# A change to a kernel

A Trainium2 kernel in raw Bass. Each change is traced through the code before it is run; then its result is given, and at the end why.

## The inputs

From the reference program:

~~~python
D_MODEL = 1024
BATCH = 1
SEQ = 256
DEPTH = 2
N_GROUPS = 4
MIX_HEADS = 4
HEAD_DIM = D_MODEL // (N_GROUPS * MIX_HEADS)
GROUP_WIDTH = MIX_HEADS * HEAD_DIM
MIX_WIDTH = N_GROUPS * GROUP_WIDTH
Q_BLOCK = 128
MLSTM_CHUNK = 64
MLSTM_CONV = 4
NSA_CMP_BLOCK = 32
NSA_CMP_STRIDE = 16
NSA_SEL_BLOCK = 64
NSA_N_SEL = 16
NSA_WINDOW = 512
NUM_BUCKETS = 32
MAX_DISTANCE = 128
D_FF = 2816
N_EXPERTS = 8
TOP_K = 2
D_FF_EXPERT = 3584
MOE_ROW_BLOCK = 128
NORM_EPS = 1e-6
MASK_VALUE = 1e30
N_DENSE = (DEPTH + 1) // 2
N_MOE = DEPTH // 2
IN_WIDTHS = (2 * GROUP_WIDTH, GROUP_WIDTH, GROUP_WIDTH, 2 * MIX_HEADS,
             GROUP_WIDTH, GROUP_WIDTH, GROUP_WIDTH, MIX_HEADS,
             GROUP_WIDTH, GROUP_WIDTH, GROUP_WIDTH,
             GROUP_WIDTH, 6 * HEAD_DIM, 3 * MIX_HEADS)
IN_WIDTH = sum(IN_WIDTHS)
kernel_name = "hybrid_parallel_heads_mlstm_fox_sb_nsa_moe"
~~~

The reference program's inputs, by name, type and shape:

~~~text
x: float32 [1, 256, 1024]
c: float32 [1, 1024]
rel_bias: float32 [32, 4]
ada_w: float32 [2, 1024, 6144]
ada_b: float32 [2, 6144]
norm1_g: float32 [2, 1024]
norm2_g: float32 [2, 1024]
w_in: float32 [2, 1024, 3224]
w_out: float32 [2, 1024, 1024]
mlstm_conv_w: float32 [2, 4, 512]
mlstm_gate_b: float32 [2, 8]
mlstm_out_g: float32 [2, 256]
fox_f_b: float32 [2, 4]
fox_q_g: float32 [2, 64]
fox_k_g: float32 [2, 64]
nsa_q_g: float32 [2, 64]
nsa_k_g: float32 [2, 3, 64]
nsa_cmp_pos: float32 [2, 32, 64]
nsa_cmp_wk: float32 [2, 2048, 64]
nsa_cmp_wv: float32 [2, 2048, 64]
nsa_gate_b: float32 [2, 12]
ffn_wg: float32 [1, 1024, 2816]
ffn_wu: float32 [1, 1024, 2816]
ffn_wd: float32 [1, 2816, 1024]
moe_router_w: float32 [1, 1024, 8]
moe_router_b: float32 [1, 8]
moe_wg: float32 [1, 8, 1024, 3584]
moe_wu: float32 [1, 8, 1024, 3584]
moe_wd: float32 [1, 8, 3584, 1024]
~~~

## The kernel

This version passes the check below. Parts that the changes do not touch are left out, as marked.

~~~python
from contextlib import ExitStack
import concourse.bass as bass
from concourse import mybir
F32 = mybir.dt.float32
U32 = mybir.dt.uint32
ALU = mybir.AluOpType
ACT = mybir.ActivationFunctionType
AX = mybir.AxisListType
D = 1024
KC = D // 128
TT = 2
S = 256
DEPTH = 2
H = 4
DH = 64
W_IN = 3224
D_FF = 2816
N_EXP = 8
# ... lines 19 to 23 left out
BLK = 128
# ... lines 25 to 45 left out
WIN = ((0, 512), (512, 512), (1032, 512), (1544, 256), (1804, 512), (2316, 512), (2828, 384))
FF_UNITS = tuple((384 * u, 384 if u < 6 else 512) for u in range(7))
FE_UNITS = tuple((512 * u, 512) for u in range(7))
# ... lines 49 to 53 left out
PAIRS_OF_K = ((6, 7), (0, 1), (2, 3), (4, 5))
def count(kinds, i):
    return sum(k in kinds for k, _ in HEADS[:i + 1])
# ... lines 57 to 72 left out
        for part in parts or (None,):
# ... lines 74 to 206 left out
    for half, tt in ((0, 0), (1, 0), (0, 1), (1, 1)):
# ... lines 208 to 220 left out
FILLED = [sum(n % PRE == s for n in range(len(SEQ))) if s < PRE else 0 for s in range(RING)]
FREED = FILLED[:PRE] + [1]
assert LOADS % RING == 0
class Step:
    def __init__(self, w, tile, y, loads, rounds, first, last, begin, end):
        self.w, self.tile, self.y, self.loads, self.rounds = w, tile, y, loads, rounds
        self.first, self.last, self.begin, self.end = first, last, begin, end
        self.slots = [n % (PRE if rounds is None else RING) for n in loads]
def dense_steps():
    return [Step(w, tt, 2 * tt, [AT[(0, "ffn", 3 * u + p)] for p in range(3)], None, tt == 0, tt == TT - 1, u == 0, u == 6)
            for u, (_, w) in enumerate(FF_UNITS) for tt in range(TT)]
def expert_steps(rounds):
    return [Step(w, 0, 0, [3 * u + p for p in range(3)], rounds, True, True, u == 0, u == 6)
            for u, (_, w) in enumerate(FE_UNITS)]
TEAMS = (((0, 0, 96), (1, 96, 128)), ((2, 0, 128),), ((3, 0, 96), (4, 96, 128)), ((5, 0, 128),), ((6, 0, 64), (7, 64, 128)))
SLOT_RANK, SLOT_CAP = (2, 7, 0, 3, 6, 1, 4, 5), (96, 32, 128, 96, 32, 128, 64, 64)
SPANS = ((0, 2), (1024, 2), (2048, 2), (3072, 1))
class Stage:
# ... lines 239 to 254 stand in the diff
        for m in st.members:
            st.load[part, piece, m] = len(MOE_LOADS)
            MOE_LOADS.append((st, part, piece, m))
    for j in range(len(STAGES) + 1):
        if j < len(STAGES):
            for part in range(2):
                for piece in range(STAGES[j].units):
                    add(STAGES[j], part, piece)
        if j:
            for unit in range(STAGES[j - 1].units):
                add(STAGES[j - 1], 2, unit)
_list_loads()
assert len(MOE_LOADS) == LOADS * N_EXP
class Ordered:
    def __init__(self, eng, own):
        self.eng, self.own, self.n, self.base = eng, own, {}, {}
    def __call__(self, ins, sem=None):
        sem = self.own if sem is None else sem
# ... lines 273 to 275 left out
        self.eng.wait_ge(sem, self.n[key] + self.base.get(key, 0))
    def also(self, sem):
        self.n[id(sem)] = self.n.get(id(sem), 0) + 1
        self.eng.sem_inc(sem, 1)
def program(nc, t, out):
    ctx = ExitStack()
    with ctx:
        def sb(name, shape, dt=F32):
# ... lines 284 to 289 left out
        xn = sb("x_norm", [128, TT, D])
# ... lines 291 to 294 left out
        bias = sb("rel_bias_tiles", [128, H, 384])
        biasc = sb("rel_bias_cmp", [128, TT * H, NCMP])
        table = sb("table", [32, H])
        onehot, future = (hT[0:p, 2 * k:2 * k + 2, :].rearrange("p a n -> p (a n)") for k, p in enumerate((32, H)))
# ... lines 299 to 301 left out
        acc = sb("ada_acc", [128, 2, 512])
        modc = sb("mod_cols", [128, 48])
        scaleA = sb("mod_scale", [128, 2, KC])
        gate = sb("gate_rows", [128, 2, D])
# ... lines 306 to 358 left out
        at = [0]
        def listed(*shape):
            n = shape[-1]
            a = pf[:, at[0]:at[0] + (n if len(shape) == 1 else shape[0] * n)]
            at[0] += a.shape[-1]
            return a if len(shape) == 1 else a.rearrange("p (t n) -> p t n", t=shape[0])
        lg, top8, topf, tw = listed(TT, N_EXP), listed(TT, 8), listed(TT, 8), listed(TT, 4)
        wts = listed(TT, N_EXP + 2)
        picked = listed(TT, N_EXP)
        rank = listed(TT, N_EXP + 2)
# ... lines 369 to 374 left out
        slots = sb("team_slots", [128, 2 * N_EXP])
        slot_rank, slot_cap = slots[:, 0:N_EXP], slots[:, N_EXP:2 * N_EXP]
# ... lines 377 to 385 stand in the diff
        def cst(name, p=128):
            a, w = CONST[name]
            return const[0:p, a:a + w]
# ... lines 389 to 391 left out
        ident, ones = cst("ident"), cst("ones")
        ones_all, minus_all = (cst(n).to_broadcast([128, 128]) for n in ("ones", "minus_ones"))
# ... lines 394 to 407 left out
        vec_seq = sem("vec_seq")
# ... lines 409 to 469 left out
        mixT_vec = sem("mixT_vec")
        wout_done = sem("wout_done")
# ... lines 472 to 478 stand in the diff
        rank_done = sem("rank_done")
        counts_done = sem("counts_done")
# ... lines 481 to 504 left out
        def down_done(eng, st, unit):
            n = st.load[2, unit, st.members[-1]]
            eng.wait_ge(ring_free[n % RING], FREED[n % RING] + n // RING + 1)
        def step_loaded(eng, st, part):
            if st.rounds is None:
                loaded(eng, st.loads[part])
            else:
                slot = st.slots[part]
                eng.wait_ge(ring_full[slot], st.rounds * 16 + 16 * (FILLED[slot] + st.loads[part] // RING + 1))
# ... lines 514 to 521 left out
        def _(sp):
            for dst, src in ((ccol[:, :], "c_cols"), (table[:, :], "rel_bias"), (onehot, "onehot"), (future, "future"), (const[:, :], "const")):
                sp.dma_start(dst, t[src]).then_inc(const_in, 16)
            sp.dma_start(par[:, :, :], t["par"].rearrange("l p n -> p l n")).then_inc(const_in, 16)
            def put(n, dst, src):
                if n >= PRE:
                    sp.wait_ge(ring_free[slot_of(n)], n // PRE)
                sp.dma_start(dst, src).then_inc(ring_full[slot_of(n)], 16)
# ... lines 530 to 535 left out
            def side_loads(l):
                sp.dma_start(gate[:, 0, :], t["ada_b"][l:l + 1, 2 * D:3 * D].to_broadcast([128, D])).then_inc(layer_in, 16)
# ... lines 538 to 545 left out
            for n, (l, kind, c) in enumerate(SEQ):
# ... lines 547 to 560 left out
                if kind == "ffn":
                    c0, w = FF_UNITS[c // 3]
                    sp.wait_ge(ring_free[slot_of(n)], n // PRE)
                    swiglu_load(slot_of(n), t[("ffn_wg", "ffn_wu", "ffn_wd")[c % 3]][0], c0, w, c % 3).then_inc(ring_full[slot_of(n)], 16)
                    continue
                c0, w = WIN[c] if kind == "win" else (512 * c, 512)
# ... lines 567 to 570 left out
            def expert_load(n, e, u, j, base):
                c0, w = FE_UNITS[u]
# ... lines 573 to 575 left out
                swiglu_load(slot, experts[j][bass.ds(e * rows, rows), :], c0, w, j).then_inc(ring_full[slot], 16)
# ... lines 577 to 609 left out
        def _(pool):
# ... lines 611 to 618 left out
        def _(act):
# ... lines 620 to 626 left out
            def norm(l, which):
# ... lines 628 to 637 left out
                if n == 0:
                    act.wait_ge(rel_ready, 1)
                    act.dma_start(scratch.ap(), relrow[:, :]).then_inc(rel_saved, 16)
                    act.dma_start(gate[:, 1, :], t["ada_b"][0:1, 5 * D:6 * D].to_broadcast([128, D])).then_inc(gate2_in, 16)
                if n == 2:
                    act.dma_start(gate[:, 1, :], t["ada_b"][1:2, 5 * D:6 * D].to_broadcast([128, D])).then_inc(gate2_in, 16)
# ... lines 644 to 648 left out
            def mixer(l):
# ... lines 650 to 699 left out
                def softplus(i):
                    e = probs[i % 2]
                    act.wait_ge(head_scores, NH * l + i + 1)
                    act.wait_ge(head_second, N_B * l + count(BKINDS, i - 2))
# ... lines 704 to 709 left out
                def head_exps(i):
                    kind, h = HEADS[i]
                    e = probs[i % 2]
                    act.wait_ge(head_shift, N_P * l + count(PKINDS, i))
# ... lines 714 to 730 left out
            def swiglu(f, steps, base, do):
                for j in range(len(steps) + 1):
# ... lines 733 to 740 left out
                    if j:
                        w = steps[j - 1].w
                        act.wait_ge(f["T"], base + j)
# ... lines 744 to 746 left out
            def gathered_in(f, ks, n, count, do, into=0, bank=2):
                act.wait_ge(f["gathered"], count)
                for k in ks:
                    do(act.activation(xT[into][:, k, 0:n], ps[bank][:, n * (k % 4):n * (k % 4) + n], ACT.Identity,
                                      scale=scaleA[:, 1, k:k + 1], bias=modc[:, 24 + k:25 + k]), f["in_act"] if k == ks[-1] else None)
            epsb = small[:, 63:64]
            dump = fT[:, :, :].rearrange("p k n -> p (k n)")
            def relative_bias():
                act.wait_ge(rel_saved, 16)
                sc = scratch.ap()
                for h in range(H):
                    for col, w, at in ((0, 128, 128), (128, 256, 0)):
                        src = bass.AP(sc.tensor, h * 512 + at, [[1, 128], [1, w]])
                        act.dma_start(bias[:, h, col:col + w], src).then_inc(bias_in, 16)
# ... lines 761 to 768 left out
            mixer(1)
            norm(1, 1)
            act.wait_ge(router_shift, 1)
# ... lines 772 to 777 stand in the diff
                before = [b for b in STAGES[:j] if unit < b.units]
                if before:
                    down_done(act, before[-1], unit)
                do(act.activation(hbT[:, unit, :], ps[6][:, :], ACT.Copy), moe["T_evac"])
            def sigmoid(j, unit):
                st = STAGES[j]
                act.wait_ge(moe["g"], st.at + unit + 1)
                if unit == st.units - 1:
                    for m in st.members:
                        act.sem_inc(ring_free[moe_slot(st, 0, st.units - 1, m)], 1)
                if j and unit == 0:
                    act.wait_ge(moe["h"], st.at)
                do(act.activation(hsigs[unit], ps[(4, 2)[unit]][:, :], ACT.Tanh, scale=0.5), moe["tanh"])
            for j in range(len(STAGES) + 1):
                if j:
                    turned_in(j - 1, 0)
                if j < len(STAGES):
                    for unit in range(STAGES[j].units):
# ... lines 796 to 805 stand in the diff
                with act.Fori(0, OVER) as i:
                    with act.If(i < n_over):
                        doe = Ordered(act, over["act_seq"])
                        doe.base = {id(over["act_seq"]): i * 3, id(over["tanh"]): i * 7, id(over["T_evac"]): i * 7,
                                    id(over["in_act"]): i}
                        gathered_in(over, range(4), BLK, i + 1, doe)
                        swiglu(over, expert_steps(0), i * 7, doe)
                        act.sem_inc(over["act_left"], 1)
                        assert doe.n[id(over["act_seq"])] == 3
        @block.tensor
        def _(pe):
            mm = nc.tensor.matmul
# ... lines 818 to 849 left out
            def mixer(l):
# ... lines 851 to 860 left out
                def proj(n, part):
# ... lines 862 to 874 left out
                    ks = range(KC) if part is None else range(4 * part, 4 * part + 4)
# ... lines 876 to 882 left out
                    else:
                        tt, c0 = (g - 1, 128) if c == 6 else (g, 0)
# ... lines 885 to 906 left out
                def fox_transposes(a):
                    if a == 0:
                        pe.wait_ge(fox_norm, l + 1)
                        pe.wait_ge(head_shift, N_P * l + count(PKINDS, HEADS.index(("mlstm", H - 1))))
# ... lines 911 to 918 left out
                def first(i):
# ... lines 920 to 924 left out
                    elif j >= 0:
                        pe.wait_ge(head_pT, N_P * l + count(PKINDS, j))
# ... lines 927 to 931 left out
                    elif kind == "mlstm":
                        pe.wait_ge(head_shift, N_P * l + count(PKINDS, i - 1))
# ... lines 934 to 960 left out
                def second(i):
# ... lines 962 to 972 left out
                    else:
                        pe.wait_ge(head_exp, N_P * l + count(PKINDS, i))
# ... lines 975 to 977 left out
                def third(i):
# ... lines 979 to 982 left out
                    else:
                        pe.wait_ge(head_pT, N_P * l + count(PKINDS, i))
                    if h == 0:
# ... lines 986 to 989 left out
                        pe.wait_ge(proj_evac, NG * l + 1 + NTH[{"mlstm": (1, 1), "fox": (3, 1), "stick": (5, 1)}.get(kind, (6, 2))])
# ... lines 991 to 1026 left out
                def compressed_scores():
                    pe.wait_ge(kv_T_evac, l + 1)
                    for tt in range(TT):
                        for h in range(H):
                            c0 = 16 * (2 * tt + h // 2)
# ... lines 1032 to 1079 left out
            def swiglu(f, steps, base, after=lambda j: None):
                def up(j, part):
# ... lines 1082 to 1090 left out
                    last.then_inc(f["gu"[part]], 1)
                def turn(j):
# ... lines 1093 to 1095 left out
                    last.then_inc(f["T"], 1)
                def down(j):
# ... lines 1098 to 1101 left out
                    pe.wait_ge(f["T_evac"], base + j + 1)
                    for half in range(2):
                        for q in range(nf):
                            last = mm(ps[st.y + half][:, :], hbT[:, j % 2, 128 * q:128 * q + 128],
                                      down_at(st.slots[2], st.w)[:, q, 512 * half:512 * half + 512],
                                      start=st.begin and q == 0, stop=st.end and q == nf - 1)
                        if f is ffn and st.end and half == 0:
                            last.then_inc(f["y_0"], 1)
# ... lines 1110 to 1114 left out
                for j in range(len(steps) + 1):
# ... lines 1116 to 1121 left out
                    if j < len(steps):
                        up(j, 1)
                    if j:
# ... lines 1125 to 1136 stand in the diff
                    pe.wait_ge(f["turn_evac"], turns)
                per_bank = len(ks) // len(banks)
# ... lines 1139 to 1145 stand in the diff
                pe.wait_ge(over["y_1" if half else "y_0"], i + 1)
                pe.wait_ge(over["turn_evac"], i + 1)
                if half:
                    pe.wait_ge(over["added"], i * 2 + 1)
                for c in range(2):
                    last = mm(ps[(2, 7)[c]][:, :], pickT[0][:, c, :], ysb[:, 512 * half:512 * half + 512], start=True, stop=True)
                last.then_inc(over["scattered"], 1)
            pe.wait_ge(const_in, 96)
            mm(ps[0][0:H, :], table[:, :], onehot, start=True, stop=True).then_inc(rel_row, 1)
# ... lines 1155 to 1165 left out
            for tt in range(TT):
                for k in range(KC):
                    last = mm(ps[7][:, 8 * tt:8 * tt + 8], hT[:, k, 128 * tt:128 * tt + 128], rw[:, k, :], start=k == 0, stop=k == KC - 1)
            last.then_inc(router_done, 1)
            pe.wait_ge(picked_ready, 1)
            for tt in range(TT):
                last = mm(ps[5][:, 0:8], ones_all, picked[:, tt, :], start=tt == 0, stop=tt == TT - 1)
            last.then_inc(counts_done, 1)
            for tt in range(TT):
                c = ps[6][:, 8 * tt:8 * tt + 8]
                mm(c, ones_all, picked[:, 0, :], start=True, stop=False)
                if tt:
                    mm(c, ones_all, picked[:, 1, :], start=False, stop=False)
                last = mm(c, cst("minus_tri"), picked[:, tt, :], start=False, stop=True)
# ... lines 1180 to 1188 stand in the diff
                    pe.wait_ge(moe["h"], st.at)
                for piece in range(2):
                    if piece < st.units:
                        moe_loaded(pe, st, part, piece)
                    for unit in range(st.units):
                        b = ps[((4, 2), (5, 3))[part][unit]]
                        for k in range(4 * piece, 4 * piece + 4):
                            for n, (m, c0, c1) in enumerate(st.lanes):
                                if st.units == 2:
                                    w = wide_at(moe_slot(st, part, piece, m))[:, k % 4, 512 * unit:512 * unit + 512]
                                else:
                                    w = view_at(moe_slot(st, part, 0, m), 512)[:, k, :]
                                last = mm(b[c0:c1, :], xT[st.team % 2][:, k, c0:c1], w, start=k == 0, stop=k == KC - 1)
                                if st.units == 2 and piece == 0 and unit == 1 and k == 3 and n == st.last_lane[m]:
                                    last.then_inc(ring_free[moe_slot(st, part, 0, m)], 1)
                        if piece:
                            last.then_inc(moe["gu"[part]], 1)
                    if between is not None:
                        between(piece)
            def moe_turn(j, unit):
                st = STAGES[j]
                pe.wait_ge(moe["h"], st.at + unit + 1)
                if st.at + unit:
                    pe.wait_ge(moe["T_evac"], st.at + unit)
                for q in range(4):
                    c = slice(q, 512, 4)
                    last = nc.tensor.transpose(ps[6][:, 128 * q:128 * q + 128], hbuf[:, unit, c], ident)
# ... lines 1216 to 1224 stand in the diff
                    end = st.end and unit == st.units - 1
                    for half in range(2):
                        for q in range(4):
                            for n, (m, c0, c1) in enumerate(st.lanes):
                                slot = moe_slot(st, 2, unit, m)
                                last = mm(ps[half][c0:c1, :], hbT[:, unit, 128 * q + c0:128 * q + c1],
                                          down_at(slot, 512)[:, q, 512 * half:512 * half + 512],
                                          start=st.begin and unit == 0 and q == 0, stop=end and q == 3)
                                if half and q == 3 and n == st.last_lane[m]:
# ... lines 1234 to 1265 stand in the diff
                        moe_turn(j - 1, piece)
                    beside(j, piece)
                if j < len(STAGES):
# ... lines 1269 to 1272 left out
                    moe_turn(j - 1, 0)
                if j:
                    moe_down(j - 1)
# ... lines 1276 to 1288 stand in the diff
                        swiglu(over, expert_steps(i * 3 + 3 * N_EXP), i * 7)
                        scatter(i, 0)
                        scatter(i, 1)
        @block.vector
        def _(dve):
            do = Ordered(dve, vec_seq)
            V = nc.vector
            TTop, TS, STT = V.tensor_tensor, V.tensor_scalar, V.scalar_tensor_tensor
# ... lines 1297 to 1301 left out
            do(TS(cond[:, :], cond[:, :], 1.0, None, ALU.add))
# ... lines 1303 to 1372 left out
            def mixer(l):
# ... lines 1374 to 1441 left out
                def compress_inputs():
                    dve.wait_ge(proj_evac, NG * l + 1 + NTH[(6, 0)])
                    for a in range(2):
                        src = slice(DH * a, DH * a + DH)
                        for odd in range(2):
                            for half in range(2):
                                tokens = kvT[src, 16 * half:16 * half + 16 * NCMP].rearrange("p (n j q) -> p q n j", n=NCMP, q=2)[:, odd]
                                pos = prm(l, "cmp_pos")[src, 16 * half:16 * half + 16].rearrange("p (o j q) -> p q o j", o=1, q=2)[:, odd]
                                dst = cmpx[DH * odd:DH * odd + DH, a, 8 * half:8 * half + 8, :].rearrange("p j n -> p n j")
# ... lines 1451 to 1454 left out
                def part1(i):
# ... lines 1456 to 1464 left out
                    if i >= 2 and HEADS[i - 2][0] in BKINDS:
                        dve.wait_ge(head_second, N_B * l + count(BKINDS, i - 2))
# ... lines 1467 to 1479 left out
                def part2(i):
# ... lines 1481 to 1484 left out
                    if kind == "mlstm":
                        dve.wait_ge(head_exp, N_P * l + count(PKINDS, i))
                        do(STT(pt, b, 0.25 * DH ** -0.5, e, ALU.mult, ALU.mult), head_pT)
                    elif kind == "stick":
                        dve.wait_ge(head_second, N_B * l + count(BKINDS, i))
                        do(TTop(pt, b, cst("strict_T"), ALU.add), stick_shift)
                    else:
                        dve.wait_ge(head_second, N_B * l + count(BKINDS, i))
                        do(V.tensor_copy(pt, b), head_pT)
                def finish(gi):
# ... lines 1495 to 1498 left out
                    dst = [mix[:, tt, cols:cols + 256].rearrange("p (h d) -> p h d", h=H) for tt in range(TT)]
# ... lines 1500 to 1600 left out
                def mix_columns(j):
                    dve.wait_ge(mixT_done, 4 * l + j + 1)
                    ks = PAIRS_OF_K[j]
# ... lines 1604 to 1618 left out
                for n, (half, tt) in enumerate(((0, 0), (1, 0), (0, 1), (1, 1))):
# ... lines 1620 to 1623 left out
                    do(TTop(wide[:, 0:512], ps[((3, 6), (7, 4))[half][tt]][:, :], gate[:, 0, 512 * half:512 * half + 512], ALU.mult))
                    do(TTop(xs, xs, wide[:, 0:512], ALU.add), x_mixed if half == 1 else None)
            def swiglu(f, steps, base, do, between=lambda j: None):
                for j, st in enumerate(steps):
                    sg, hb = hsig[:, 0:st.w], hbuf[:, j % 2, 0:st.w]
                    dve.wait_ge(f["tanh"], base + j + 1)
                    if j >= 2:
                        dve.wait_ge(f["T"], base + j - 1)
# ... lines 1632 to 1634 left out
                        dve.sem_inc(ring_free[st.slots[1]], 1)
                    do(STT(hb, hb, 0.5, ps[5][:, 0:st.w], ALU.mult, ALU.mult), f["h"])
                    between(j)
# ... lines 1638 to 1669 stand in the diff
                xs = x[:, tt, 512 * half:512 * half + 512]
                do(TTop(xs, ps[bank][:, :], xs, ALU.add), moe["added"])
            def add_over(half, column, count):
                dve.wait_ge(over["scattered"], count)
                for tt in range(TT):
                    xs = x[:, tt, 512 * half:512 * half + 512]
                    doe(STT(xs, ps[(2, 7)[tt]][:, :], wts[:, tt, bass.ds(column, 1)], xs, ALU.mult, ALU.add), over["added"] if tt else None)
            def add_residual(tt, half, y):
                xs, g = x[:, tt, 512 * half:512 * half + 512], gate[:, 1, 512 * half:512 * half + 512]
# ... lines 1679 to 1683 left out
            def modulation(j):
                l, c = ADA_FFN[j]
                a = acc[:, c % 2, :]
# ... lines 1687 to 1702 left out
            for tt in range(TT):
                dve.wait_ge(ffn["y_0"], tt + 1)
# ... lines 1705 to 1730 left out
            do(TTop(perm, over_first(cpos, N_EXP), bc(slot_rank, N_EXP), ALU.is_equal))
# ... lines 1732 to 1734 left out
            do(TTop(row_tmp, perm[0:1, :, :], over_first(cst("iota", 1)[:, 0:N_EXP], N_EXP), ALU.mult))
            do(V.tensor_reduce(o_exp, row_tmp, AX.X, ALU.add))
            do(V.tensor_copy(orderi[0:1, :], o_exp), order_ready)
            def into_slots(dst, src):
                for tt in range(TT):
                    do(TTop(perm_tmp[:, N_EXP * tt:N_EXP * tt + N_EXP, :], perm, over_first(src[:, tt, :], N_EXP), ALU.mult))
                for tt in range(TT):
                    do(V.tensor_reduce(dst[:, tt, :], perm_tmp[:, N_EXP * tt:N_EXP * tt + N_EXP, :], AX.X, ALU.add))
            dve.wait_ge(rank_done, 1)
# ... lines 1744 to 1750 stand in the diff
            do(TTop(o_is, o_cnt, slot_cap[0:1, :], ALU.is_gt))
            do(V.tensor_tensor_scan(o_run, o_one, o_is, 0.0, ALU.mult, ALU.add))
            for k in range(OVER):
                do(TS(o_tmp, o_run, float(k + 1), None, ALU.is_equal))
                do(TTop(o_tmp, o_tmp, o_is, ALU.mult))
                do(TTop(o_cnt, o_tmp, o_exp, ALU.mult))
                do(TTop(o_tmp, o_tmp, cst("iota", 1)[:, 0:N_EXP], ALU.mult))
                do(V.tensor_reduce(o_id[:, k:k + 1], o_tmp, AX.X, ALU.add))
                do(V.tensor_reduce(o_id[:, OVER + 1 + k:OVER + 2 + k], o_cnt, AX.X, ALU.add))
# ... lines 1760 to 1765 stand in the diff
            do(V.reciprocal(tw[:, :, 1:2], tw[:, :, 1:2]))
            do(TTop(tw[:, :, 2:3], tw[:, :, 0:1], tw[:, :, 1:2], ALU.mult))
            for tt in range(TT):
                w, one = wts_e[:, tt, :], wtmp[:, 0:N_EXP]
                do(TS(w, iota8, topf[:, tt, 0:1], tw[:, tt, 1:2], ALU.is_equal, ALU.mult))
# ... lines 1771 to 1777 stand in the diff
                before = [b for b in STAGES[:j] if unit < b.units]
                if before:
                    dve.wait_ge(moe["T"], before[-1].at + unit + 1)
                do(STT(hbuf[:, unit, :], hsigs[unit], 1.0, ps[(4, 2)[unit]][:, :], ALU.add, ALU.mult))
            def multiplied(j, unit):
                st = STAGES[j]
                dve.wait_ge(moe["u"], st.at + unit + 1)
                if unit == st.units - 1:
                    for m in st.members:
# ... lines 1787 to 1817 stand in the diff
            per_over = 13
            with dve.If(n_over > 0):
                with dve.Fori(0, OVER) as i:
                    with dve.If(i < n_over):
                        e = dve.value_load(overi[0:1, bass.ds(i, 1)], min_val=0, max_val=N_EXP - 1)
                        doe = Ordered(dve, over["vec_seq"])
                        doe.base = {id(over["vec_seq"]): i * per_over, id(over["h"]): i * 7, id(over["onehot"]): i,
# ... lines 1825 to 1836 stand in the diff
                        assert doe.n[id(over["vec_seq"])] == per_over, doe.n[id(over["vec_seq"])]
            dve.sem_inc(x_final, TT)
_RAW = ["x", "ada_w", "ada_b", "w_in", "w_out", "rel_bias", "nsa_cmp_wk", "nsa_cmp_wv", "ffn_wg", "ffn_wu", "ffn_wd",
        "moe_router_w", "moe_wg", "moe_wu", "moe_wd"]
def constants():
# ... lines 1842 to 1845 left out
    def put(name, a):
        at, w = CONST[name]
        assert a.shape[1] == w, name
        c[:a.shape[0], at:at + w] = a
# ... lines 1850 to 1852 left out
    put("ident", np.eye(128, dtype=f))
# ... lines 1854 to 1863 left out
    onehot = ((np.arange(32)[:, None] == bucket[None, :]).astype(f))
# ... lines 1865 to 1873 left out
        def at(name, p0, p1, k0=0, k1=None):
# ... lines 1875 to 1919 left out
~~~

## The check

Each version is built for the chip and then run in the instruction-level simulator with its race detector on. The run must end, and the outputs must be finite and agree with the reference within bounds. A version can fail by a data race, a semaphore race, a deadlock, NaN or inf, wrong values, a read of memory that it has not written, or a refusal by the build. The simulator fills memory that was never written with NaN and refuses most reads of bytes that still belong to an earlier tile.

## Change 1, to the kernel above

~~~diff
--- before.py
+++ after.py
@@ -239,16 +239,25 @@
     def __init__(self, team, s, at):
         self.team, self.s, self.at = team, s, at
         self.f0, self.units = SPANS[s]
-        self.begin, self.end = s == 0, s == len(SPANS) - 1
+        self.first, self.last = s == 0, s == len(SPANS) - 1
         self.members = range(len(TEAMS[team]))
         width = min(32 if (c1 - c0) % 64 else c1 - c0 for _, c0, c1 in TEAMS[team])
         self.lanes = [(m, a, a + width) for m, (_, c0, c1) in enumerate(TEAMS[team]) for a in range(c0, c1, width)]
         self.last_lane = [max(n for n, lane in enumerate(self.lanes) if lane[0] == m) for m in self.members]
         self.load = {}
 STAGES = []
-for _t in range(len(TEAMS)):
+for _teams in ((0, 1), (2, 3), (4,)):
     for _s in range(len(SPANS)):
-        STAGES.append(Stage(_t, _s, sum(st.units for st in STAGES)))
+        for _t in _teams:
+            STAGES.append(Stage(_t, _s, sum(st.units for st in STAGES)))
+for _j, _st in enumerate(STAGES):
+    _st.begin = _j == 0 or STAGES[_j - 1].team != _st.team
+    _st.end = _j == len(STAGES) - 1 or STAGES[_j + 1].team != _st.team
+    _st.run = sum(b.end for b in STAGES[:_j])
+FIRST = [min(_j for _j, _st in enumerate(STAGES) if _st.team == _t) for _t in range(len(TEAMS))]
+GATHER_A, GATHER_B = {2: (6, 2), 3: (8, 0), 4: (14, 2)}, {2: (7, 1), 3: (8, 2), 4: (15, 1)}
+RETURN_IN = {9: 0, 10: 1, 17: 2, 18: 3}
+PICKED_IN, WEIGHED_IN, TURNED_IN = {5: (2, 3), 13: (4,)}, {11: (2, 3), 13: (4,)}, {1: (0, 1), 11: (2, 3), 13: (4,)}
 MOE_LOADS = []
 def _list_loads():
     def add(st, part, piece):
@@ -377,9 +386,12 @@
         overi = sb("overflow_experts", [1, 16], mybir.dt.int32)
         orderi = sb("expert_order", [1, 8], mybir.dt.int32)
         pick = [acc[:, 0, :].rearrange("p (t q n) -> p q t n", t=TT, q=2)[:, q] for q in range(2)]
-        pickT = [acc[:, 1, 256 * q:256 * q + 256].rearrange("p (t n) -> p t n", t=TT) for q in range(2)]
+        pickT_area = [acc[:, 1, :], bias[:, :, :].rearrange("p h n -> p (h n)")[:, 1024:1536]]
+        pickT = [pickT_area[q // 2][:, 256 * (q % 2):256 * (q % 2) + 256].rearrange("p (t n) -> p t n", t=TT) for q in range(4)]
         ysb = fT[:, :, :].rearrange("p a n -> p (a n)")
         hsigs = [hsig, wide[:, :]]
+        bias_flat = bias[:, :, :].rearrange("p h n -> p (h n)")
+        ysum = [ysb, bias_flat[:, 0:1024]]
         xT = [hT, cmp_region[:, 0:1024].rearrange("p (k n) -> p k n", k=KC)]
         scratch = nc.dram_tensor("rel_scratch", [H, 512], F32)
         ps = [ctx.enter_context(nc.psum_tensor(f"bank{i}", [128, 512], F32)) for i in range(8)]
@@ -472,7 +484,7 @@
         x_mixed = sem("x_mixed")
         ffn = {n: sem("ffn_" + n) for n in ("g", "u", "tanh", "h", "T", "T_evac", "d", "y_0", "seq")}
         moe, over = ({n: sem(f"{p}_{n}") for n in (
-            "g", "u", "tanh", "h", "T", "T_evac", "d", "onehot", "turned", "turn_evac", "gathered", "in_act", "in_vec",
+            "g", "u", "tanh", "h", "T", "T_evac", "d", "y_taken", "onehot", "turned", "turn_evac", "gathered", "in_act", "in_vec",
             "y_0", "y_1", "scattered", "added", "act_seq", "vec_seq", "act_left",
             "vec_left")} for p in ("moe", "over"))
         picked_ready = sem("picked_ready")
@@ -772,6 +784,7 @@
             do(act.activation(tw[:, :, 0:1], tw[:, :, 0:1], ACT.Exp), router_exp)
             act.preload_act_table(ACT.Tanh)
             gathered_in(moe, range(4), BLK, 1, do, bank=7)
+            gathered_in(moe, range(4), BLK, 3, do, into=1, bank=3)
             def turned_in(j, unit):
                 st = STAGES[j]
                 act.wait_ge(moe["T"], st.at + unit + 1)
@@ -796,10 +809,9 @@
                         sigmoid(j, unit)
                 if j and STAGES[j - 1].units == 2:
                     turned_in(j - 1, 1)
-                if j < len(STAGES) and STAGES[j].team < len(TEAMS) - 1:
-                    team, s = STAGES[j].team, STAGES[j].s
-                    if s == 2:
-                        gathered_in(moe, range(4), BLK, 2 * team + 3, do, into=(team + 1) % 2, bank=7)
+                for team, (at, _) in GATHER_A.items():
+                    if at == j:
+                        gathered_in(moe, range(4), BLK, 2 * team + 1, do, into=team % 2, bank=7)
             act.wait_ge(over_ready, 1)
             n_over = act.value_load(overi[0:1, OVER:OVER + 1], min_val=0, max_val=OVER)
             with act.If(n_over > 0):
@@ -1125,12 +1137,13 @@
                         down(j - 1)
                     after(j)
                 free_down(len(steps) - 1)
-            def turn_picks(f, q, count):
+            def turn_picks(f, qs, count):
                 pe.wait_ge(f["onehot"], count)
-                for tt in range(TT):
-                    last = nc.tensor.transpose(ps[7][:, 128 * tt:128 * tt + 128], pick[q][:, tt, :], ident)
+                for at, q in enumerate(qs):
+                    for tt in range(TT):
+                        last = nc.tensor.transpose(ps[7][:, 256 * at + 128 * tt:256 * at + 128 * tt + 128], pick[q][:, tt, :], ident)
                 last.then_inc(f["turned"], 1)
-            def gather(f, ks, n, picks=None, turns=None, banks=(2, 7)):
+            def gather(f, ks, n, picks=None, turns=None, banks=(2, 7), q=0):
                 if picks is not None:
                     pe.wait_ge(f["onehot"], picks)
                 if turns is not None:
@@ -1139,7 +1152,7 @@
                 for at, k in enumerate(ks):
                     b, c0 = banks[at // per_bank], n * (at % per_bank)
                     for tt in range(TT):
-                        last = mm(ps[b][:, c0:c0 + n], xn[:, tt, 128 * k:128 * k + 128], acc[:, 0, 256 * tt:256 * tt + n],
+                        last = mm(ps[b][:, c0:c0 + n], xn[:, tt, 128 * k:128 * k + 128], acc[:, 0, 256 * tt + 128 * q:256 * tt + 128 * q + n],
                                   start=tt == 0, stop=tt == TT - 1)
                 last.then_inc(f["gathered"], 1)
             def scatter(i, half):
@@ -1180,9 +1193,11 @@
             last.then_inc(rank_done, 1)
             gather(moe, range(4), BLK, 1, banks=(7,))
             gather(moe, range(4, 8), BLK, banks=(2,))
+            gather(moe, range(4), BLK, 2, banks=(3,), q=1)
+            gather(moe, range(4, 8), BLK, banks=(4,), q=1)
             def moe_up(j, part, between=None):
                 st = STAGES[j]
-                if st.begin and part == 0:
+                if st.first and part == 0:
                     pe.wait_ge(moe["in_act"], st.team + 1)
                     pe.wait_ge(moe["in_vec"], st.team + 1)
                 if j:
@@ -1216,9 +1231,8 @@
                 last.then_inc(moe["T"], 1)
             def moe_down(j):
                 st = STAGES[j]
-                if st.begin and st.team:
-                    pe.wait_ge(moe["y_0"], st.team)
-                    pe.wait_ge(moe["y_1"], st.team)
+                if st.begin and st.run:
+                    pe.wait_ge(moe["y_taken"], 2 * st.run)
                 for unit in range(st.units):
                     moe_loaded(pe, st, 2, unit)
                     pe.wait_ge(moe["T_evac"], st.at + unit + 1)
@@ -1234,32 +1248,33 @@
                                     last.then_inc(ring_free[slot], 1)
                         if end and half == 0:
                             last.then_inc(moe["d"], 1)
-            def moe_scatter(team, n, bank=7, added=True):
+            def moe_scatter(team, n, bank=7):
                 half, tt = divmod(n, 2)
                 pe.wait_ge(moe["y_1" if half else "y_0"], team + 1)
                 if n == 0:
-                    pe.wait_ge(moe["turn_evac"], team + 1)
-                if added and n:
+                    pe.wait_ge(moe["turn_evac"], team // 2 + 1)
+                if bank == 7 and team + n:
                     pe.wait_ge(moe["added"], 4 * team + n)
-                mm(ps[bank][:, :], pickT[team % 2][:, tt, :], ysb[:, 512 * half:512 * half + 512],
+                mm(ps[bank][:, :], pickT[team % 4][:, tt, :], ysum[team % 2][:, 512 * half:512 * half + 512],
                    start=True, stop=True).then_inc(moe["scattered"], 1)
             def beside(j, at):
-                team, s = STAGES[j].team, STAGES[j].s
-                if s == 1:
-                    if team:
-                        moe_scatter(team - 1, at)
-                    elif at == 0:
-                        turn_picks(moe, 1, 2)
-                if team < len(TEAMS) - 1:
-                    if (s, at) == (2, 0):
-                        if team:
-                            pe.wait_ge(moe["added"], 4 * team)
-                        turn_picks(moe, 1, team + 3)
-                    elif (s, at) == (2, 2):
-                        gather(moe, range(4), BLK, None, team + 2, banks=(7,))
-                    elif (s, at) == (3, 1):
-                        pe.wait_ge(moe["in_act"], team + 2)
-                        gather(moe, range(4, 8), BLK, banks=(7,))
+                if j in RETURN_IN:
+                    moe_scatter(RETURN_IN[j], at)
+                if at == 0 and j in TURNED_IN:
+                    teams = TURNED_IN[j]
+                    if teams == (2, 3):
+                        pe.wait_ge(moe["added"], 8)
+                    elif teams == (4,):
+                        pe.wait_ge(moe["turn_evac"], 2)
+                    turn_picks(moe, (0, 1) if len(teams) == 2 else (1,), {0: 3, 2: 5, 4: 6}[teams[0]])
+                for team in range(2, len(TEAMS)):
+                    if GATHER_A[team] == (j, at):
+                        if team != 3:
+                            pe.wait_ge(moe["turn_evac"], 1 if team == 2 else 3)
+                        gather(moe, range(4), BLK, {2: 4, 3: 4, 4: 6}[team], banks=(7,), q=int(team == 3))
+                    if GATHER_B[team] == (j, at):
+                        pe.wait_ge(moe["in_act"], team + 1)
+                        gather(moe, range(4, 8), BLK, banks=(7,), q=int(team == 3))
             for j in range(len(STAGES) + 1):
                 def between(piece):
                     if j and piece < STAGES[j - 1].units:
@@ -1276,13 +1291,13 @@
                 if j < len(STAGES):
                     beside(j, 3)
             for n in range(4):
-                moe_scatter(len(TEAMS) - 1, n, (7, 2, 3, 4)[n], added=False)
+                moe_scatter(len(TEAMS) - 1, n, (7, 2, 3, 4)[n])
             pe.wait_ge(over_ready, 1)
             n_over = pe.value_load(overi[0:1, OVER:OVER + 1], min_val=0, max_val=OVER)
             with pe.If(n_over > 0):
                 with pe.Fori(0, OVER) as i:
                     with pe.If(i < n_over):
-                        turn_picks(over, 0, i + 1)
+                        turn_picks(over, (0,), i + 1)
                         gather(over, range(KC), BLK, i + 1, i + 1)
                         pe.wait_ge(over["in_act"], i + 1)
                         pe.wait_ge(over["in_vec"], i + 1)
@@ -1638,32 +1653,43 @@
             def onehot_over(e):
                 for tt in range(TT):
                     doe(TS(pick[0][:, tt, :], cst("iota"), over_rank[:, tt, bass.ds(e, 1)], None, ALU.is_equal), over["onehot"] if tt else None)
-            def onehot(team):
+            def onehot(team, counted):
                 for tt in range(TT):
                     for at, c0, c1 in TEAMS[team]:
-                        do(TS(pick[0][:, tt, c0:c1], cst("iota")[:, 0:c1 - c0], rank[:, tt, at:at + 1], None, ALU.is_equal),
-                           moe["onehot"] if team == 0 and tt and c1 == 128 else None)
-            def onehot_weighted(team):
+                        do(TS(pick[team % 2][:, tt, c0:c1], cst("iota")[:, 0:c1 - c0], rank[:, tt, at:at + 1], None, ALU.is_equal),
+                           moe["onehot"] if counted and tt and c1 == 128 else None)
+            def onehot_weighted(team, counted, into):
                 for tt in range(TT):
                     for at, c0, c1 in TEAMS[team]:
-                        do(TS(pick[1][:, tt, c0:c1], cst("iota")[:, 0:c1 - c0], rank[:, tt, at:at + 1], wts[:, tt, 2 + at:3 + at],
-                              ALU.is_equal, ALU.mult), moe["onehot"] if tt and c1 == 128 else None)
-            def picks_turned(f, count, do, into=0):
+                        do(TS(pick[into][:, tt, c0:c1], cst("iota")[:, 0:c1 - c0], rank[:, tt, at:at + 1], wts[:, tt, 2 + at:3 + at],
+                              ALU.is_equal, ALU.mult), moe["onehot"] if counted and tt and c1 == 128 else None)
+            def picks_turned(f, count, do, dst):
                 dve.wait_ge(f["turned"], count)
-                do(V.tensor_copy(pickT[into], ps[7][:, 0:256].rearrange("p (t n) -> p t n", t=TT)), f["turn_evac"])
+                do(V.tensor_copy(dst, ps[7][:, 0:dst.shape[-1]]), f["turn_evac"])
             def gathered_in(f, ks, n, count, do, into=0, bank=7):
                 dve.wait_ge(f["gathered"], count)
                 for k in ks:
                     do(TS(xT[into][:, k, 0:n], ps[bank][:, n * (k % 4):n * (k % 4) + n], scaleA[:, 1, k:k + 1],
                           modc[:, 24 + k:25 + k], ALU.mult, ALU.add), f["in_vec"] if k == ks[-1] else None)
-            def y_out(f, half, do):
+            def y_out(half):
                 c = slice(512 * half, 512 * half + 512)
-                do(TTop(ysb[:, c], ps[half][:, :], gate[:, 1, c], ALU.mult), f["y_1" if half else "y_0"])
-            def team_out(team):
-                dve.wait_ge(moe["d"], team + 1)
-                y_out(moe, 0, do)
-                down_done(dve, STAGES[len(SPANS) * team + len(SPANS) - 1], 0)
-                y_out(moe, 1, do)
+                doe(TTop(ysb[:, c], ps[half][:, :], gate[:, 1, c], ALU.mult), over["y_1" if half else "y_0"])
+            def run_out(st):
+                for half in range(2):
+                    c = slice(512 * half, 512 * half + 512)
+                    y = ysum[st.team % 2][:, c]
+                    if half:
+                        down_done(dve, st, st.units - 1)
+                    else:
+                        dve.wait_ge(moe["d"], st.run + 1)
+                    if st.first:
+                        do(V.tensor_copy(y, ps[half][:, :]), moe["y_taken"])
+                        continue
+                    whole = st.team == len(TEAMS) - 1
+                    if not whole:
+                        do(TTop(y, ps[half][:, :], y, ALU.add), moe["y_taken"])
+                    if st.last:
+                        do(TTop(y, ps[half][:, :] if whole else y, gate[:, 1, c], ALU.mult), moe["y_1" if half else "y_0"])
             def add_team(team, n, bank=7):
                 half, tt = divmod(n, 2)
                 dve.wait_ge(moe["scattered"], 4 * team + n + 1)
@@ -1744,7 +1770,8 @@
             do(STT(rank_e, picked[:, :, :], -1000.0, rank_e, ALU.mult, ALU.add))
             do(TTop(rank_e, rank_e, ps[6][:, 0:16].rearrange("p (t n) -> p t n", t=TT), ALU.add))
             into_slots(rank[:, :, 0:N_EXP], rank_e)
-            onehot(0)
+            onehot(0, True)
+            onehot(1, True)
             do(TTop(row_tmp, perm[0:1, :, :], over_first(ps[5][0:1, 0:N_EXP], N_EXP), ALU.mult))
             do(V.tensor_reduce(o_cnt, row_tmp, AX.X, ALU.add))
             do(V.memset(o_one, 1.0))
@@ -1760,6 +1787,7 @@
             do(V.tensor_copy(o_id[:, OVER:OVER + 1], o_run[:, 7:8]))
             do(V.tensor_copy(overi[0:1, 0:2 * OVER + 1], o_id[:, 0:2 * OVER + 1]), over_ready)
             gathered_in(moe, range(4, KC), BLK, 2, do, bank=2)
+            gathered_in(moe, range(4, KC), BLK, 4, do, into=1, bank=4)
             do(TTop(over_rank, rank[:, :, 0:N_EXP], over_first(slot_cap, TT), ALU.subtract))
             dve.wait_ge(router_exp, 1)
             do(TS(tw[:, :, 1:2], tw[:, :, 0:1], 1.0, None, ALU.add))
@@ -1771,7 +1799,8 @@
                 do(TS(one, iota8, topf[:, tt, 1:2], tw[:, tt, 2:3], ALU.is_equal, ALU.mult))
                 do(TTop(w, w, one, ALU.add))
             into_slots(wts[:, :, 2:N_EXP + 2], wts_e)
-            onehot_weighted(0)
+            onehot_weighted(0, False, 0)
+            onehot_weighted(1, True, 1)
             def gated(j, unit):
                 st = STAGES[j]
                 dve.wait_ge(moe["tanh"], st.at + unit + 1)
@@ -1787,31 +1816,34 @@
                         dve.sem_inc(ring_free[moe_slot(st, 1, st.units - 1, m)], 1)
                 do(STT(hbuf[:, unit, :], hbuf[:, unit, :], 0.5, ps[(5, 3)[unit]][:, :], ALU.mult, ALU.mult), moe["h"])
             for j, st in enumerate(STAGES):
-                team, s = st.team, st.s
-                following = team + 1 if team < len(TEAMS) - 1 else None
-                if s == 1:
-                    if team:
-                        add_team(team - 1, 0)
-                    else:
-                        picks_turned(moe, 1, do)
-                if s == 2 and following:
-                    onehot(following)
-                    onehot_weighted(following)
-                    picks_turned(moe, following + 1, do, following % 2)
+                returned = RETURN_IN.get(j)
+                if returned is not None:
+                    add_team(returned, 0)
+                for team in PICKED_IN.get(j, ()):
+                    onehot(team, team == 3)
+                for team in WEIGHED_IN.get(j, ()):
+                    onehot_weighted(team, team > 2, 0 if team == 2 else 1)
+                if j in TURNED_IN:
+                    n = TURNED_IN[j][0] // 2
+                    picks_turned(moe, n + 1, do, pickT_area[n % 2][:, 0:256 * len(TURNED_IN[j])])
                 for unit in range(st.units):
                     gated(j, unit)
-                if s == 1 and team:
-                    add_team(team - 1, 1)
-                if s == 3 and following:
-                    gathered_in(moe, range(4, KC), BLK, 2 * following + 2, do, into=following % 2, bank=7)
+                if returned is not None:
+                    add_team(returned, 1)
+                for team, (at, hook) in GATHER_B.items():
+                    if (at, hook) == (j, 1):
+                        gathered_in(moe, range(4, KC), BLK, 2 * team + 2, do, into=team % 2, bank=7)
                 for unit in range(st.units):
                     multiplied(j, unit)
-                if s == 0 and team:
-                    team_out(team - 1)
-                if s == 1 and team:
-                    add_team(team - 1, 2)
-                    add_team(team - 1, 3)
-            team_out(len(TEAMS) - 1)
+                for team, (at, hook) in GATHER_B.items():
+                    if (at, hook) == (j, 2):
+                        gathered_in(moe, range(4, KC), BLK, 2 * team + 2, do, into=team % 2, bank=7)
+                if returned is not None:
+                    add_team(returned, 2)
+                    add_team(returned, 3)
+                if j and STAGES[j - 1].end:
+                    run_out(STAGES[j - 1])
+            run_out(STAGES[-1])
             for n in range(4):
                 add_team(len(TEAMS) - 1, n, (7, 2, 3, 4)[n])
             n_over = dve.value_load(overi[0:1, OVER:OVER + 1], min_val=0, max_val=OVER)
@@ -1825,12 +1857,12 @@
                                     id(over["turn_evac"]): i, id(over["in_vec"]): i, id(over["y_0"]): i, id(over["y_1"]): i,
                                     id(over["added"]): i * 2}
                         onehot_over(e)
-                        picks_turned(over, i + 1, doe)
+                        picks_turned(over, i + 1, doe, acc[:, 1, 0:256])
                         gathered_in(over, range(4, KC), BLK, i + 1, doe)
                         swiglu(over, expert_steps(0), i * 7, doe)
                         dve.wait_ge(over["d"], i * 7 + 7)
                         for half in range(2):
-                            y_out(over, half, doe)
+                            y_out(half)
                         for half in range(2):
                             add_over(half, e + 2, i * 2 + (half + 1))
                         dve.sem_inc(over["vec_left"], 1)
~~~

### Trace

1. Hunks in order.
- Stage: `first/last` by span; `begin/end/run` by team change; paired team order; tables for gathers, turns and returns.
- Buffers: `pickT` gains a second area in `bias` 1024:1536; `ysum[1]` is `bias` 0:1024.
- Semaphores: `y_taken` added.
- ACT: a second initial `gathered_in(..., 3, into=1, bank=3)`; later ones by `GATHER_A`.
- PE: `turn_picks` takes a list, filling up to 512 columns of bank 7; `gather` takes `q`; two new initial gathers go into banks 3 and 4.
- PE: `moe_up` waits on `st.first`; `moe_down` waits `y_taken`; `moe_scatter` and `beside` are rewritten.
- DVE: `onehot`, `onehot_weighted`, `picks_turned`, `run_out`; `gathered_in(..., 4, into=1, bank=4)`; a new stage loop.
- Overflow: `turn_picks(over, (0,), ...)`, `y_out(half)`, and an explicit destination for the turned picks.

2. Stage numbers. j=0..7 alternate teams 0,1; 8..15 alternate 2,3; 16..19 are team 4. Units are 2,2,2,2,2,2,1,1 for each pair, so `at` is 0,2,4,6,8,10,12,13, then 14 to 27, then 28,30,32,34. Stages 0 to 15 each begin and end a run; 16 begins run 16 and 19 ends it.

3. Do the `y_taken` counts meet? For j=1, `pe.wait_ge(moe["y_taken"], 2)`: `run_out(STAGES[0])` gives one increment per half through `if st.first`. Stage 6 gives two through `if not whole`. For j=16 the wait is 32, and 16 runs give 32. Run 16 increments none and nobody waits. DVE reaches `run_out(STAGES[j-1])` after `multiplied(j)`, whose up matmuls PE issues before `moe_down(j)`, so no cycle shows.

4. One-hot counts. `onehot(0, True)` gives 1 and `onehot(1, True)` gives 2; each team has one piece with `c1 == 128`. `pick[1]` lies at 256*t+128, and the gather with `q=1` reads `acc[:, 0, 256*tt+128:...]`. The addresses agree. `onehot_weighted(0, False, 0)` overwrites `pick[0]` only after DVE has waited `gathered` 4. The Trainium skill's TensorE page says matmuls complete in program order, so the gathers have read it. `onehot_weighted(1, True, 1)` gives 3, the count that `turn_picks` uses at j=1. Then `onehot(3, True)` gives 4, the weighted picks of team 3 give 5 and those of team 4 give 6. These match the waits.

5. The new initial gathers. PE issues:
`gather(moe, range(4), BLK, 1, banks=(7,))`, gathered 1;
`gather(moe, range(4, 8), BLK, banks=(2,))`, gathered 2;
`gather(moe, range(4), BLK, 2, banks=(3,), q=1)`, gathered 3;
`gather(moe, range(4, 8), BLK, banks=(4,), q=1)`, gathered 4.
Readers: ACT reads bank 7 (`in_act` 1), then bank 3 (`in_act` 2). DVE reads bank 2 (`in_vec` 1), then bank 4 (`in_vec` 2).

6. Who writes banks 3 and 4 next? PE goes straight to `moe_up(0, ...)`. The bank is `ps[((4, 2), (5, 3))[part][unit]]`: part 0 unit 0 is bank 4, unit 1 is bank 2; part 1 is banks 5 and 3. So the first expert matmul, k=0 with `start=True`, writes bank 4. Has DVE finished `gathered_in(moe, range(4, KC), BLK, 4, do, into=1, bank=4)` by then?

7. The waits before that write. `if st.first and part == 0` with team 0 gives `in_act >= 1` and `in_vec >= 1`. `if j:` is false at j=0. `moe_loaded` concerns weight DMAs in the ring. Nothing asks for `in_vec >= 2` until stage 1, whose team is 1. The increment `in_vec` 1 comes from the k=7 read of bank 2; the four reads of bank 4 stand after it on DVE. Hence PE may write all 512 columns of bank 4 while the four `TS` read it. In the code before the change bank 4 held no gather, and `in_vec` 1 covered bank 2.

8. Could another chain close it? Weight loads depend on `ring_free` and `order_ready`; the latter is incremented before DVE even reaches `rank_done`. `between` at j=0 does no turn, and `beside(0, at)` finds no entry. DVE's next wait from PE is `router_exp` and, later, the stage semaphores, which hold DVE and not PE. The chain stays open. Bank 3 is alike: part 1 unit 1 of stage 0 writes it, while ACT's bank 3 read counts only in `in_act` 2, and part 1 has no such wait. The ACT tanh of stage 0 follows that read on ACT, yet PE awaits nothing from ACT before part 1. The skill's PSUM page warns that a TensorE write against a VectorE or ScalarE read of one bank and quadrant is a collision.

9. Rest of bank 7. The turn at j=1 writes bank 7 after `in_act >= 1`, so team 0's gather has been read. The gather at (6,2) waits `turn_evac` 1; (7,1) waits `in_act` 3; (8,0) follows stage 8's own `in_vec >= 3`; (8,2) waits `in_act` 4. Stage 9 waits `in_vec >= 4` in `moe_up` before its scatter. The turn at j=11 waits `added` 8, and that at 13 waits `turn_evac` 2. The (14,2) gather waits `turn_evac` 3. These close.

10. Reused SBUF. `ysum[0]` is rewritten by team 2 in `run_out(STAGES[8])` at DVE j=9, after `add_team(0, 3)` has awaited the last scatter of team 0. Team 1 and `ysum[1]` do the same at j=10. `pickT` of team 4 lands on area 0 at j=13, after `added` 8. The `bias` area held mixer data whose final reads precede the router by the data path.

11. Operand rules. `picks_turned` copies up to 512 fp32 from one bank to a plain SBUF slice, which is legal. `TTop(y, ps[half], y, ALU.add)` has one PSUM input. The overflow body keeps its instruction count: two one-hots, one copy and two `y_out` calls as before.

12. Weighing. Counts, indices and later reuses hold. The first fault met is in stage 0: the bank 4 matmul is ordered only behind `in_vec` 1, while the bank 4 reads finish at `in_vec` 2. The missing order exists on every schedule, since no semaphore path joins the two; the bank 3 pair is the same fault on ACT. Wrong values could follow from it, but the race detector should meet the unordered accesses first. The forecast is a data race.

Verdict before the run: it fails with a data race (chance of passing: 6 in 100).

### Result

The version failed with a data race.

~~~text
PsumBankConflict: PSUM bank conflict (core 0): PE WRITE(bank4) and the earlier DVE READ(bank4) both use PSUM bank 4, partitions 0-31, and nothing orders them: the earlier instruction is DVE instruction #748 and engine PE is only synchronized with DVE instructions through #744.
Prior Instruction I-9280 : DVE TensorScalarPtr wait:S[vec_seq]>=504 out=[dt.float32@cmp_region_set+896:[[2048, 128], [1, 128]]] in=[dt.float32@bank4_set+384:[[512, 128], [1, 128]], dt.float32@mod_scale_set+15:[[16, 128], [1, 1]], dt.float32@mod_cols_set+31:[[48, 128], [1, 1]]] op0=AluOpType.mult reverse0=False op1=AluOpType.add reverse1=False apply_transpose=False is_tensor_scalar_addr=False is_scalar_tensor_tensor=False is_tensor_tensor_scan=False negate_second_output=False  update:S[moe_in_vec]++1
Current Instruction I-4379 :  PE Matmult wait:S[ring_full1]>=144 out=[dt.float32@bank4_set:[[512, 32], [1, 512]]] in=[dt.float32@ring_set:[[28672, 128], [1, 512]], dt.float32@h_T_set:[[2048, 128], [1, 32]]] start_tensor_calc=True stop_tensor_calc=False tile_size=(128, 32) tile_position=(0, 0) 
~~~

## Trying a fix

Steps 6 to 8 found this fault: I-4379 is stage 0's first matmul on bank 4, and DVE I-9280 is the k=7 read, the second `moe_in_vec` increment. Stage 0 must wait for count 2 of both `in_vec` and `in_act`, which also covers bank 3.

~~~diff
--- before.py
+++ after.py
@@ -1199,6 +1199,6 @@
                 st = STAGES[j]
                 if st.first and part == 0:
-                    pe.wait_ge(moe["in_act"], st.team + 1)
-                    pe.wait_ge(moe["in_vec"], st.team + 1)
+                    pe.wait_ge(moe["in_act"], max(st.team, 1) + 1)
+                    pe.wait_ge(moe["in_vec"], max(st.team, 1) + 1)
                 if j:
                     pe.wait_ge(moe["h"], st.at)
~~~

Teams 0 and 1 now both wait for count 2, so every read of banks 3 and 4 precedes stage 0; later teams keep their counts. Both second increments need only `gathered` 3 and 4, issued before the wait, so no cycle arises. The remaining risk is a hidden race: `cmp_region` is now written earlier, and the place of hook 2 relative to the last `xT[0]` reads is left out. The other counts agree, so a pass is likely. Chance of passing: 85 in 100.

The patched version passed the check.

The run confirms that waiting for count 2 on both semaphores clears the bank 4 message; the patched version was not run on a chip. It cures the fault and keeps the change. The bank 3 half was not tested alone. "Both second increments need only `gathered` 3 and 4" is false: `rank_done` and `gathered` 1 and 2 stand before them too. Stage 0 gives up overlap with team 1's reads; `in_act` 2 could wait until part 1.

## Why change 1 failed

The rule is that PE may write a 32-partition quadrant of a PSUM bank only when it is ordered after every earlier access by another engine to that same bank and quadrant. Before the change bank 4 held no gather, so `in_vec` 1 was enough.

A chip could be harmed. The PSUM page says TensorE writing while VectorE reads one bank and quadrant raises `PSUM_COLLISION` and that the reader mostly gets wrong data; a write that lands before the read would also destroy gathered inputs. How often timing would expose it was not measured.

The trace in hindsight. Steps 6 and 7 decided it. Two remarks in step 8 are false, though neither carries the forecast. `router_exp` is not a wait from PE: ACT increments it with its Exp activation. And PE does await something from ACT before part 1, namely `in_act` 1 in part 0, which does not cover the bank 3 read. Step 8's "The chain stays open" passed over the left-out body of `moe_loaded`; the message settles that for bank 4. Its bank 3 pair on ACT is likely the same fault but was not reported; the patched version orders it by `in_act` 2. Step 10's claim that the mixer's `bias` reads are over rested on left-out lines; the patched version keeps that reuse and ran clean in the simulator. Step 9 left the gather at (15,1) unlisted; it waits `in_act` 5.

To carry over. When a gather for a later consumer is put into an extra PSUM bank, find the next writer of that bank and check that its wait counts the new reads, not only the earlier consumer's increment on the same semaphore.
